# A change to a kernel

A Trainium2 kernel in raw Bass. Each change is traced through the code before it is run; then its result is given, and at the end why.

## The inputs

From the reference program:

~~~python
D_MODEL = 1024
BATCH = 1
SEQ = 2048
DEPTH = 2
DEC_BATCH = 8
DEC_SEQ = 16
PAST_LEN = 128
CHUNK = 64
N_PAST_CHUNKS = 8
PAST_BAND = N_PAST_CHUNKS * CHUNK
BAND = (N_PAST_CHUNKS + 1) * CHUNK
MIX_WIDTH = 3 * D_MODEL // 4
X_WIDTH = D_MODEL // 4
D_INNER = MIX_WIDTH + X_WIDTH
HD_A = 64
H_A = MIX_WIDTH // HD_A
REL_CLIP = 128
DK_B = 128
DV_B = 128
H_B = MIX_WIDTH // DK_B
H_X = 4
HD_X = X_WIDTH // H_X
N_MEM = 256
N_MIXERS = 2
N_A = (DEPTH + 1) // 2
N_B = DEPTH // 2
D_PROJ = 3 * MIX_WIDTH + X_WIDTH + D_INNER
EPS = 1e-6
NEG = -1e30
F32 = jnp.float32
kernel_name = 'hybrid_streaming_encoder_step'
_drawn_inputs = setup_inputs
def setup_inputs(seed: int = 0) -> dict:
    key = jax.random.key(seed)
    ks = jax.random.split(key, 18)
    band_len = min(PAST_BAND, PAST_LEN)
    def nrm(k, shape, s=1.0):
        return s * jax.random.normal(k, shape, F32)
    return {
        'x_prompt': nrm(ks[0], (BATCH, SEQ, D_MODEL)),
        'x_sample': nrm(ks[1], (DEC_BATCH, DEC_SEQ, D_MODEL)),
        'cache_a_k': nrm(ks[2], (N_A, DEC_BATCH, band_len, H_A, HD_A)),
        'cache_a_v': nrm(ks[3], (N_A, DEC_BATCH, band_len, H_A, HD_A)),
        'state_b': nrm(ks[4], (N_B, DEC_BATCH, H_B, DK_B, DV_B), 0.3),
        'cache_mem_k': nrm(ks[5], (DEPTH, DEC_BATCH, N_MEM, H_X, HD_X)),
        'cache_mem_v': nrm(ks[6], (DEPTH, DEC_BATCH, N_MEM, H_X, HD_X)),
        'mem_prompt': nrm(ks[7], (BATCH, N_MEM, D_MODEL)),
        'ln_g': 1.0 + nrm(ks[8], (DEPTH, D_MODEL), 0.02),
        'w_in': nrm(ks[9], (DEPTH, D_MODEL, D_PROJ), D_MODEL ** -0.5),
        'w_out': nrm(ks[10], (DEPTH, D_INNER, D_MODEL), D_INNER ** -0.5),
        'rel_bias_table': nrm(ks[11], (N_A, H_A, 2 * REL_CLIP + 1), 0.5),
        'lower_bounds': nrm(ks[12], (N_B, MIX_WIDTH)),
        'hgrn_norm_g': 1.0 + nrm(ks[13], (N_B, MIX_WIDTH), 0.02),
        'mem_norm_g': 1.0 + nrm(ks[14], (DEPTH, D_MODEL), 0.02),
        'w_mem_kv': nrm(ks[15], (DEPTH, D_MODEL, 2 * X_WIDTH), D_MODEL ** -0.5),
        'final_g': 1.0 + nrm(ks[16], (D_MODEL,), 0.02),
    }
def setup_inputs(seed=0):
    import zlib
    import numpy as np
    out = dict(_drawn_inputs(seed))
    spreads = {}
    factors = {'hgrn_norm_g': 6.024, 'mem_norm_g': 2.773, 'final_g': 2.858}
    for name, (base, spread) in spreads.items():
        noise = np.random.default_rng([zlib.crc32(name.encode()), seed]).standard_normal(out[name].shape)
        drawn = base * np.exp(spread * noise) if base else spread * noise
        out[name] = __import__('jax').numpy.asarray(drawn.astype(out[name].dtype))
    for name, factor in factors.items():
        out[name] = (out[name] * factor).astype(out[name].dtype)
    return out
~~~

## The kernel

This version passes the check below. Parts that the changes do not touch are left out, as marked.

~~~python
from contextlib import ExitStack
import concourse.bass as bass
from concourse import mybir
F32 = mybir.dt.float32
F32R = mybir.dt.float32r
U32 = mybir.dt.uint32
ALU = mybir.AluOpType
ACT = mybir.ActivationFunctionType
AX_X = mybir.AxisListType.X
P = 128
D = 1024
KD = D // P
# ... lines 13 to 17 left out
MIX = 768
MG = MIX // P
HA, HD = 12, 64
HX = 4
NMEM = 256
# ... lines 23 to 25 left out
BAND = 640
# ... lines 27 to 52 left out
def wait(eng, sem, value):
    if not (isinstance(value, int) and value <= 0):
        eng.wait_ge(sem, value)
# ... lines 56 to 67 left out
class Semaphores:
# ... lines 69 to 72 left out
    def __call__(self, name):
        self.held.append(self.ctx.enter_context(self.nc.semaphore(name)))
        return self.held[-1]
    def software(self, name):
        return self._software.enter_context(self.nc.semaphore(name))
# ... lines 78 to 87 left out
        first = [n for n in numbers if n - 1 not in numbers]
# ... lines 89 to 94 left out
        for out, src in self.loads:
            sp.dma_start(out, src).then_inc(self.sem, 16)
    def wait(self, eng):
        eng.wait_ge(self.sem, 16 * len(self.loads))
# ... lines 99 to 109 left out
class Early:
    COUNT, TILES = 5, [TS, 0, 1, 2, 3]
# ... lines 112 to 114 left out
        self.first = Ahead(sem, "pj1_first0")
        self.first.buf = sb_far("pj1_wraw0", [P, KD, 2 * P])
        self.first.loads = [(self.first.buf[:], w_in[1].rearrange("(k p) (c n) -> c p k n", p=P, n=2 * P)[ORDER[0]])]
# ... lines 118 to 142 left out
    RING = 5
# ... lines 144 to 150 left out
        self.vring = sb("pb_v", [P, self.RING, MIX])
        self.raw = [sb(f"pb_raw{i}", [P, KD, P])[:] for i in range(2)]
        self.q = sb("pb_q0", [P, MG, P])
        self.xq = sb("pb_xq0", [P, 2, P])
# ... lines 155 to 171 left out
        for part, at in ((half, 511), (new, 639)):
# ... lines 173 to 181 left out
        for at, to, src, done in ((0, self.raw[0], part(mk, 0, 0), self.s_raw[0]), (1, self.raw[1], part(mk, 0, 1), self.s_raw[0]),
                                  (2, self.vspare[:, 0], part(mv, 0, 0), self.s_val[0]),
                                  (3, self.vspare[:, 1], part(mv, 0, 1), self.s_val[0]),
                                  (4, self.late[0], part(mk, 1, 0), self.s_raw[1]), (5, self.late[1], part(mk, 1, 1), self.s_raw[1]),
                                  (6, self.vspare[:, 2], part(mv, 1, 0), self.s_val[1]),
                                  (7, self.q[:], cols(GQ, MG), self.s_ldq), (8, self.xq[:], cols(GX, 2), self.s_ldq),
# ... lines 188 to 196 left out
        self.ins = sb("sm_in", [P, 4, MIX])
# ... lines 198 to 200 left out
        self.xq = sb("sm_xq", [P, 2, P])
# ... lines 202 to 219 left out
    def step(self, nc, dve, i):
        m, two = 1 << (i - 1), self.two
        if i == 1:
            dve.wait_ge(self.s_q1, 1)
        else:
            dve.wait_ge(self.s_st, i - 1)
            dve.wait_ge(self.s_ca, i - 1)
        n = MIX // (2 * m)
        tot = two(self.tm[m], 1)
        nc.vector.tensor_tensor(two(self.qm[2 * m], m)[:, :, 1], two(self.qm[m], m)[:, :, 1],
                                tot[:, :, 0].to_broadcast([P, n, m]), ALU.mult)
        nc.vector.tensor_tensor(two(self.km[2 * m], m)[:, :, 0], two(self.km[m], m)[:, :, 0],
                                tot[:, :, 1].to_broadcast([P, n, m]), ALU.mult)
        nc.vector.tensor_tensor(self.tm[2 * m].unsqueeze(2), tot[:, :, 0], tot[:, :, 1], ALU.mult).then_inc(self.s_st, 1)
# ... lines 234 to 292 left out
class Terms:
# ... lines 294 to 296 left out
    ON_DVE, ON_POOL = (0, 1, 3), (5, 6)
# ... lines 298 to 301 left out
        self.raw, self.first = [], []
# ... lines 303 to 347 left out
        on, done = (nc.vector, self.s_dve) if j in self.ON_DVE else (nc.gpsimd, self.s_pool)
# ... lines 349 to 370 left out
        elif j in self.PLAIN:
# ... lines 372 to 399 left out
def hybrid_encoder(nc, x_prompt, x_sample, cache_a_k, cache_a_v, state_b, cache_mem_k, cache_mem_v, mem_prompt,
# ... lines 401 to 404 left out
    with top, nc.allow_non_contiguous_dma(reason="channel vectors onto partitions, and the small bias table"):
        def dram(name, shape):
            return nc.dram_tensor(name, shape, F32, kind="Internal").ap()
        def sb_in(ctx):
            return lambda name, shape, dt=F32: ctx.enter_context(nc.sbuf_tensor(name, shape, dt))
        def sb_far_in(ctx):
            return lambda name, shape, dt=F32: ctx.enter_context(nc.sbuf_tensor(name, shape, dt, side="right"))
        def ps_in(ctx):
            return lambda name, shape, dt=F32: ctx.enter_context(nc.psum_tensor(name, shape, dt))
# ... lines 414 to 507 left out
def begin(nc, sem, sb_in, ps_in, v, x, w, x_of, keep):
# ... lines 509 to 511 left out
    RING, PIECES, PER = 5, 8, 2
# ... lines 513 to 530 left out
        at = max(0, 2 * (s - 1))
# ... lines 532 to 535 left out
    with ExitStack() as ctx:
        sb, ps = sb_in(ctx), ps_in(ctx)
# ... lines 538 to 545 left out
        TP = [[ps(f"bg_tp{i}{h}", [P, 512]) for h in range(2)] for i in range(2)]
        KV = [ps(f"bg_kv{i}", [P, 512]) for i in range(4)]
        with nc.Block() as block:
            @block.sync
            def _(sp):
                def load(s):
                    if s >= RING:
                        sp.wait_ge(s_tp, 2 * (s - RING) + 2)
                    if is_mem(s):
                        t = mem_rows(s)
                        src = v["mem_prompt"][0, t * P:(t + 1) * P]
                    else:
                        src = x_of(order[s])
# ... lines 559 to 775 left out
def project(nc, l, sem, ps_in, v, x, w, x_of, proj, keep, room, early, samp, opening):
    ident, g_ln, neg_half = v["ident"], v["g_ln"], v["neg_half"]
    ALL, TILES = PASSES * STEPS, 4 * (PASSES - 1)
# ... lines 779 to 793 left out
        at = (i - 1) % 2 * P + (SHALF if i < 3 else 0)
# ... lines 795 to 815 left out
    with ExitStack() as ctx:
        ps = ps_in(ctx)
# ... lines 818 to 831 left out
        TP = ps(f"pj{l}_tp", [P, 512])
        SPACE = [B76[:, 0], B76[:, 1], B1[:], B52[:, 1], B4[:], B52[:, 0], TP[:], B3[:]]
        BANK = [B1[:], B52[:, 1], B4[:], B52[:, 0], B3[:], B76[:, 1], B76[:, 0]]
# ... lines 835 to 853 left out
        with nc.Block() as block:
# ... lines 855 to 972 left out
            def _(act):
                def copy(step):
                    q, j = divmod(step, TERMS)
                    n = x.width(q // WPAIRS)
                    act.wait_ge(s_mm, step + 1)
                    if j == 0:
                        if q >= NOUT:
                            act.wait_ge(s_st[q % NOUT], stored(q - NOUT))
                        nc.scalar.copy(halves(q, 0, 0, "both"), twice(BANK[0][:, 0:n], n)).then_inc(s_cp, 1)
                    else:
                        row, h = (1, 0) if j == 1 else (0, 1)
                        nc.scalar.copy(half(q, row, h), BANK[j][:, 0:n]).then_inc(s_cp, 1)
# ... lines 985 to 1060 left out
            def _(dve):
                def combine(step):
# ... lines 1063 to 1065 left out
                    if j == 2:
                        dve.wait_ge(s_cp, 3 * q + 2)
                        to, what, op = halves(q, 0, 0, "down"), twice(BANK[2][:, 0:n], n), ALU.add
                    if j == 3:
                        dve.wait_ge(s_cp, 3 * q + 3)
                        dve.wait_ge(s_cb, 4 * q + 1)
                        to, what, op = halves(q, 0, 0, "both"), B52[:, :, 0:n], ALU.subtract
                    if j == 4:
                        dve.wait_ge(s_cb, 4 * q + 2)
                        to, what, op = halves(q, 0, 1, "down"), twice(BANK[4][:, 0:n], n), ALU.add
                    if j == 6:
                        dve.wait_ge(s_cb, 4 * q + 3)
                        to, what, op = halves(q, 0, 0, "both"), B76[:, :, 0:n], ALU.add
# ... lines 1079 to 1239 left out
class Next:
    MASKED, BLK = 6, P // 4
# ... lines 1242 to 1247 left out
        self.xq = sb("hg_xq", [P, 2, P])
# ... lines 1249 to 1259 left out
        for buf, src in ((self.q, self.cols(proj, GQ, MG, t)), (self.f, self.cols(proj, GK, MG, t)), (self.k, self.cols(kgate, 0, MG, t))):
# ... lines 1261 to 1265 left out
def sample_mix(nc, sem, sb_in, sb_far_in, ps_in, v, o_s, woh, wol, wor, samp, ahead):
# ... lines 1267 to 1275 left out
    s_ti, s_ia, s_tk, s_ka, s_kt, s_ke = (sem(f"sm_{n}") for n in ("ti", "ia", "tk", "ka", "kt", "ke"))
    s_sc, s_mn, s_exp, s_xt, s_xp, s_pv = (sem(f"sm_{n}") for n in ("sc", "mn", "exp", "xt", "xp", "pv"))
    s_qz, s_kz, s_o, s_kv, s_dec, s_new = (sem(f"sm_{n}") for n in ("qz", "kz", "o", "kv", "dec", "new"))
    s_sq, s_ms, s_rs, s_rx, s_wh, s_wl, s_wlp = (sem(f"sm_{n}") for n in ("sq", "ms", "rs", "rx", "wh", "wl", "wlp"))
    with ExitStack() as ctx:
        sb, ps = sb_in(ctx), ps_in(ctx)
# ... lines 1282 to 1286 left out
        raw, xq = samp.raw, samp.xq
# ... lines 1288 to 1296 left out
        mn, tot, rx = (sb(f"sm_{n}", [P, HX]) for n in ("mn", "tot", "rx"))
        qz = [sb(f"sm_qz{i}", [P, SB * P]) for i in range(2)]
        seen = sb("sm_se", [P, HX, 512])
        se = [seen[:, u] for u in range(HX)]
# ... lines 1301 to 1304 left out
        X = [XA[:, 512 * i:512 * (i + 1)] for i in range(4)]
        TP = [ps(f"sm_TP{i}", [P, 512]) for i in range(2)]
# ... lines 1307 to 1317 left out
        with nc.Block() as block:
# ... lines 1319 to 1376 left out
            def _(pe):
# ... lines 1378 to 1391 left out
                def six(src, s_done):
                    for c in range(2):
                        for h, hs, at in heads_of(c):
                            ins = nc.tensor.transpose(TP[c][:, at], src[:, hs], ident[:])
                    ins.then_inc(s_done, 1)
# ... lines 1397 to 1408 left out
                def scores(u):
                    if u == 0:
                        pe.wait_ge(s_lx, 16)
                        pe.wait_ge(s_ke, SB)
                        pe.wait_ge(s_cp, 2 * (LEVELS - 1))
                    if u == 2:
                        pe.wait_ge(s_cp, 2 * LEVELS)
                    g, po = u // 2, HD * (u % 2)
                    for qd in range(QUADS):
                        rows = slice(QR * qd, QR * (qd + 1))
                        ins = nc.tensor.matmul(score_bank(u)[rows, :], xq[po:po + HD, g, rows],
                                               kT[qd // 2][po:po + HD, g, 512 * (qd % 2):512 * (qd % 2 + 1)], start=True, stop=True)
                    ins.then_inc(s_sc, 1)
# ... lines 1422 to 1502 left out
            def _(dve):
# ... lines 1504 to 1559 left out
                for h in range(MG):
                    if h + 2 < MG:
                        spread_queries(h + 2)
                    if h == MG - 1:
                        dve.wait_ge(s_sq, MG)
                        nc.vector.tensor_scalar(ms[:], ssq[:], 1.0 / P, EPS, ALU.mult, ALU.add).then_inc(s_ms, 1)
                        dve.wait_ge(s_exp, HX)
# ... lines 1567 to 1583 left out
            def _(act):
                def keys_copy(b):
                    act.wait_ge(s_kt, b + 1)
                    nc.scalar.copy(kT[b // 4][:, :, 2 * P * (b % 4):2 * P * (b % 4 + 1)], TP[b % 2][:].rearrange("p (g n) -> p g n", g=2)).then_inc(s_ke, 1)
                def six_copy(dst, s_turned, s_done):
                    act.wait_ge(s_turned, 1)
                    for c in range(2):
                        nc.scalar.copy(dst[:, 384 * c:384 * c + 384], TP[c][:, 0:384]).then_inc(s_done, 1)
                def exp(u):
                    act.wait_ge(s_mn, u + 1)
                    nc.scalar.activation(se[u][:], se[u][:], ACT.Exp, bias=mn[:, u:u + 1], scale=-1.0,
                                         accum_out=tot[:, u:u + 1]).then_inc(s_exp, 1)
                def probs(u):
                    act.wait_ge(s_xt, u + 1)
                    nc.scalar.copy(pt[u][:], TP[u % 2][:]).then_inc(s_xp, 1)
# ... lines 1599 to 1609 left out
                def weights_high(r):
                    k = ROWS[r]
                    act.wait_ge(s_lw[r], 16)
                    act.wait_ge(s_sc, HX)
# ... lines 1614 to 1638 left out
def prompt_band(nc, l, sem, sb_in, sb_far_in, ps_in, v, early, opening):
    ident, proj, mem_kT, mem_v, seqmask = (v[n] for n in ("ident", "proj", "mem_kT", "mem_v", "seqmask"))
    PAIRS, RING, LOW = KD, Opening.RING, 3
    TILES = NT + 1
    U_ALL = TILES * PAIRS
# ... lines 1644 to 1646 left out
    s_sc, s_min, s_exp, s_rs, s_tp, s_eva, s_evd, s_pv, s_gr = (
        sem(f"pb_{n}") for n in ("sc", "min", "exp", "rs", "tp", "eva", "evd", "pv", "gr"))
    s_tv, s_va, s_vd, s_y, s_yh, s_yl, s_op, s_xadd, s_bias, s_rb = (
        sem(f"pb_{n}") for n in ("tv", "va", "vd", "y", "yh", "yl", "op", "xadd", "bias", "rb"))
    s_kt, s_kea, s_ked, s_tk, s_tka, s_tkd, s_off, s_wl, s_wh = (
        sem(f"pb_{n}") for n in ("kt", "kea", "ked", "tk", "tka", "tkd", "off", "wl", "wh"))
    s_ldk, s_ldx = ([sem(f"pb_{n}{i}") for i in range(2)] for n in ("ldk", "ldx"))
    s_ldq, s_ldv, s_ldg = ([first, sem(f"pb_{n}1")] for n, first in (("ldq", opening.s_ldq), ("ldv", opening.s_ldv), ("ldg", opening.s_ldg)))
    s_raw = opening.s_raw + [sem(f"pb_raw{i}") for i in range(3, PAIRS)]
    s_val = opening.s_val + [sem(f"pb_val{i}") for i in range(3, PAIRS)]
# ... lines 1657 to 1661 left out
    with ExitStack() as ctx:
        sb, ps = sb_in(ctx), ps_in(ctx)
# ... lines 1664 to 1676 left out
        kring = sb("pb_k", [P, MG, RING * P])
        sb("pb_held", [P, opening.HELD])
        vring, tT = opening.vring, opening.vT
        q = [opening.q, sb("pb_q1", [P, MG, P])]
        xq = [opening.xq, sb("pb_xq1", [P, 2, P])]
        gt = [opening.gate, sb("pb_gate1", [P, KD, P])]
        xt = [sb(f"pb_x{i}", [P, D]) for i in range(2)]
        se = [[sb(f"pb_se{i}{h}", [P, BAND]) for h in range(2)] for i in range(2)]
        pt = [[sb(f"pb_pt{i}{h}", [P, BAND + (P if h else 8)]) for h in range(2)] for i in range(2)]
        mn = sb("pb_mn", [P, 4])
# ... lines 1687 to 1690 left out
        rb = [sb(f"pb_rb{i}", [P, P]) for i in range(2)]
        yh = [sb("pb_yh0", [P, KD, P], F32R), yh1]
# ... lines 1693 to 1700 stand in the diff
        kspare = kring[:, 4:6, P:RING * P].rearrange("p g (b n) -> p g b n", n=P)
        own, late = opening.raw, opening.late
        offs = xt[1][:, 0:512]
        KEYS = [own, late, [opening.k2], [own[0]], [late[0]], [vspare[:, 0]], [own[0]], [late[0]]]
        VALS = [[vspare[:, 0], vspare[:, 1]], [vspare[:, 2], kspare], [opening.v2], [own[1]], [late[1]], [vspare[:, 1]],
                [vspare[:, 2]], [own[1]]]
        TURN = [OP[:], SC[0][:, 512:1024], SC[1][:, 512:1024]]
        def turned_half(p):
            at = P + p % 2 * 2 * P
            return slice(at, at + 2 * P)
        def keys_of(p, qd):
            if p == 0:
                return kring[:, qd, P:RING * P]
            return wspare[:, qd] if p == 1 else kring[:, qd, turned_half(p)]
# ... lines 1715 to 1718 left out
        def is_cross(T, p):
            return T > 0 and p >= MG
        def group_of(T, p):
            return p if T else (p - XP) % KD
        def tiles_of(T, p):
            if T == 0:
                return 4 if p < XP else 3
            return min(T, RING) if p < MG else NMEM // P
        def low_of(n):
            return min(LOW, (n + 1) // 2)
        def step(u):
            return divmod(u, PAIRS)
# ... lines 1731 to 1734 left out
        def rounds_before(p):
            return sum(rounds(i) for i in range(p))
# ... lines 1737 to 1747 stand in the diff
        with nc.Block() as block:
            @block.sync
            def _(sp):
# ... lines 1751 to 1753 left out
                def load_queries(T):
                    sp.dma_start(q[T % 2][:], cols(GQ, MG, T)).then_inc(s_ldq[T % 2], 16)
                    sp.dma_start(xq[T % 2][:], cols(GX, 2, T)).then_inc(s_ldq[T % 2], 16)
                def load_keys(T):
                    slot = T % RING
                    sp.dma_start(kring[:, :, slot * P:(slot + 1) * P], cols(GK, MG, T)).then_inc(s_ldk[T % 2], 16)
                def load_values(T):
                    wait(sp, s_tv, T)
                    sp.dma_start(tT[:], cols(GV, MG, T)).then_inc(s_ldv[T % 2], 16)
# ... lines 1763 to 1768 left out
                def cached(bufs, src, g, s_in):
                    n = 2 * SB // len(bufs) if len(bufs) == 2 else SB
                    for i, buf in enumerate(bufs):
# ... lines 1772 to 1789 left out
                def store_values(T):
                    sp.wait_ge(s_va, T + 1)
                    sp.wait_ge(s_vd, T + 1)
# ... lines 1793 to 1797 left out
                    sp.dma_start(out, vring[:, T % RING]).then_inc(s_vo, 16)
# ... lines 1799 to 1827 left out
                sp.wait_ge(s_sc, 2 * (PAIRS - 1))
# ... lines 1829 to 1837 left out
                for T in range(2, TILES):
                    sp.wait_ge(s_sc, 2 * PAIRS * (T - 1))
                    load_queries(T)
                    load_values(T)
                    if T > RING:
                        sp.wait_ge(s_sc, 2 * (PAIRS * (T - 1) + MG))
                    load_keys(T)
                    if T == 2:
                        sp.wait_ge(s_min, 2 * PAIRS)
# ... lines 1847 to 1851 left out
                sp.wait_ge(s_min, 2 * (PAIRS * NT + MG))
# ... lines 1853 to 1867 left out
            def _(pool):
# ... lines 1869 to 1871 left out
                def spread(u):
# ... lines 1873 to 1875 left out
                    nc.gpsimd.tensor_copy(rb[u % 2][:].rearrange("p (h n) -> p h n", n=HD),
                                          rs[:, at:at + 2].unsqueeze(2).to_broadcast([P, 2, HD])).then_inc(s_rb, 1)
                for u in range(U_ALL):
# ... lines 1879 to 1883 left out
                    pool.wait_ge(s_evd, 2 * u + 2)
# ... lines 1885 to 1901 left out
            def _(pe):
                def keys_turn(p, r):
# ... lines 1904 to 1908 left out
                    for i in range(4):
                        j = 4 * r + i
                        src = KEYS[p][j // 8][:, j % 8]
                        ins = nc.tensor.transpose(TURN[n % 3][:, i * P:(i + 1) * P], src, ident[:])
                    ins.then_inc(s_kt, 1)
                def scores_sample(u, p):
                    done = rounds_before(p + 1)
                    pe.wait_ge(s_kea, (done + 1) // 2)
                    pe.wait_ge(s_ked, done // 2)
                    wait(pe, s_min, 2 * u)
                    for qd in range(QUADS):
                        rows = slice(QR * qd, QR * (qd + 1))
                        for h in range(2):
                            po = HD * h
                            if p < XP:
                                ins = nc.tensor.matmul(SC[h][rows, 0:512], xq[0][po:po + HD, p, rows], keys_of(p, qd)[po:po + HD],
                                                       start=True, stop=True)
                                if qd == QUADS - 1:
                                    ins.then_inc(s_sc, 1)
                            else:
                                nc.tensor.matmul(SC[h][rows, 0:2 * P], q[0][po:po + HD, p - XP, rows], keys_of(p, qd)[po:po + HD],
                                                 start=True, stop=True)
                    if p >= XP:
                        if p == XP:
                            pe.wait_ge(s_ldk[0], 16)
                        for h in range(2):
                            po = HD * h
                            nc.tensor.matmul(SC[h][:, 2 * P:3 * P], q[0][po:po + HD, p - XP], kring[po:po + HD, p - XP, 0:P],
                                             start=True, stop=True).then_inc(s_sc, 1)
                def scores(u):
                    T, p = step(u)
                    if p == 0:
                        pe.wait_ge(s_ldq[T % 2], 32 * (T // 2 + 1))
                        if T:
                            pe.wait_ge(s_ldk[T % 2], 16 * (T // 2 + 1))
# ... lines 1944 to 1979 stand in the diff
                    low = low_of(n)
# ... lines 1981 to 1994 stand in the diff
                    if T == 0 and p == MG + 1 and h == 0:
                        pe.wait_ge(s_va, 2)
                        pe.wait_ge(s_vd, 2)
                    for i in range(n):
# ... lines 1999 to 2004 stand in the diff
                def values_sample(p):
                    pt_of = pt[p % 2]
                    slot = p % 4 * P
                    pe.wait_ge(s_val[p], 16 * (len(VALS[p]) + (1 if p == 1 else 0)))
                    if p >= XP:
                        for h in range(2):
                            c = (p - XP) * P + h * HD
                            nc.tensor.matmul(OB[HD * h:HD * h + HD, slot:slot + P], vring[:, 0, c:c + HD], pt_of[h][:, 2 * P:3 * P],
                                             start=True, stop=False)
                    n = 4 if p < XP else 2
                    for qd in range(QUADS):
                        at = qd * QR
                        for i in range(n):
                            if p < XP:
                                j = (2 * qd + i // 2) * 2 + i % 2
                                if p == 1 and j >= 8:
                                    src = kspare[:, (j - 8) // 4, (j - 8) % 4]
                                else:
                                    src = VALS[p][j // 8][:, j % 8]
                            else:
                                src = VALS[p][0][:, 2 * qd + i]
                            for h in range(2):
                                ins = nc.tensor.matmul(OB[HD * h:HD * h + HD, slot + at:slot + at + QR], src[:, h * HD:(h + 1) * HD],
# ... lines 2028 to 2031 left out
                def values(u):
                    T, p = step(u)
                    n = tiles_of(T, p)
                    pe.wait_ge(s_eva, 2 * u + 2)
                    pe.wait_ge(s_evd, 2 * u + 2)
# ... lines 2037 to 2041 left out
                    slot = slice(p % 4 * P, (p % 4 + 1) * P)
                    for i in range(n):
                        for h in range(2):
                            rows = slice(HD * h, HD * h + HD)
                            if is_cross(T, p):
                                c = 2 * (p - MG) + h
                                val = mem_v[:, l, i, c * HD:(c + 1) * HD]
                            else:
                                val = vring[:, (T + 1 - n + i) % RING, (2 * p + h) * HD:(2 * p + h + 1) * HD]
# ... lines 2051 to 2057 stand in the diff
                    return ins
                def turn_values(T):
# ... lines 2060 to 2066 stand in the diff
                        pe.wait_ge(s_ldk[0], 16)
                        pe.wait_ge(s_va, 1)
                        pe.wait_ge(s_vd, 1)
                    else:
                        pe.wait_ge(s_eva, 2 * U_ALL)
# ... lines 2072 to 2078 stand in the diff
                        half, k = divmod(c, KD)
                        if part == 0 and k == 0:
                            wait(pe, s_xadd, 2 * job + half)
# ... lines 2082 to 2087 left out
                        cs = slice(half * 512, half * 512 + 512)
# ... lines 2089 to 2097 left out
                scores(0)
# ... lines 2099 to 2103 left out
                for p in range(PAIRS):
                    turn(p, 0)
                    if 0 < p < PAIRS - 2:
                        keys_turn(p + 2, 0)
                    scores(p + 1)
                    turn(p, 1)
                    if p + 2 < PAIRS:
# ... lines 2111 to 2114 left out
                scores(PAIRS + 1)
                for u in range(PAIRS, U_ALL, 2):
# ... lines 2117 to 2123 left out
                    if p == MG and T < NT:
                        turn_values(T + 1)
                    turn(u + 1, 1)
# ... lines 2127 to 2136 stand in the diff
            @block.vector
            def _(dve):
                def low_min(u, h):
                    T, p = step(u)
                    at = 2 * (u % 2) + h
# ... lines 2142 to 2148 stand in the diff
                    elif T == 0:
                        if p == XP and h == 0:
                            dve.wait_ge(s_sb, 32 * SB)
                        add = bias[:, 2 * (p - XP) + h, 0:SWIDE]
                    else:
# ... lines 2154 to 2160 stand in the diff
                    dve.wait_ge(s_exp, 2 * u + 2)
                    nc.vector.reciprocal(rs[:, at:at + 2], tot[:, at:at + 2]).then_inc(s_rs, 1)
                def high(u, h):
                    T, p = step(u)
                    n = tiles_of(T, p)
# ... lines 2166 to 2174 left out
                    ins.then_inc(s_evd, 1)
                def keys_high(p, r):
# ... lines 2177 to 2180 left out
                    else:
                        dve.wait_ge(s_sc, 2 * (p - 1))
                        ins = nc.vector.tensor_copy(kring[:, 2 * r:2 * r + 2, turned_half(p)],
                                                    TURN[n % 3].rearrange("p (a n) -> p a n", a=2))
                    ins.then_inc(s_ked, 1)
                def values_high(T):
# ... lines 2187 to 2193 stand in the diff
                def weights_low(i):
                    k = FIRST[i]
# ... lines 2196 to 2210 left out
                def add(job, half):
                    dve.wait_ge(s_op, 2 * job + half + 1)
                    dve.wait_ge(s_ldx[job % 2], 16 * (job // 2 + 1))
                    cs = slice(half * 512, half * 512 + 512)
                    nc.vector.tensor_tensor(xt[job % 2][:, cs], xt[job % 2][:, cs], OP[:], ALU.add).then_inc(s_xadd, 1)
                link = Chain(dve, s_off)
                link(nc.vector.tensor_reduce(par[:], seqmask[:].rearrange("p (b two) -> p two b", two=2), AX_X, ALU.add))
# ... lines 2218 to 2222 left out
                low_min(0, 0)
                low_min(0, 1)
# ... lines 2225 to 2227 left out
                for p in range(PAIRS):
                    high(p, 0)
                    inverse(p)
                    if p == 4:
                        low_part(0, 0)
                    low_min(p + 1, 0)
                    high(p, 1)
                    low_min(p + 1, 1)
                    if p + 2 < PAIRS:
                        keys_high(p + 2, 1)
                    if chunk_of(p - 1) is not None:
                        weights_low(chunk_of(p - 1))
                    if p % 4 == 3:
                        dve.wait_ge(s_pv, p + 1)
                        dve.wait_ge(s_gr, p + 1)
# ... lines 2243 to 2256 stand in the diff
                    if p == MG and T < NT:
                        values_high(T + 1)
                    if u == PAIRS:
                        weights_low(6)
                    high(u + 1, 1)
                    if p % 4 == 0:
                        low_part(T - 1 if p == 0 else T, 1 - p // 4)
# ... lines 2264 to 2271 stand in the diff
                        dve.wait_ge(s_pv, u + 2)
                        dve.wait_ge(s_gr, u + 2)
# ... lines 2274 to 2287 left out
            def _(act):
                def exp(u, h):
                    T, p = step(u)
                    at = 2 * (u % 2) + h
                    act.wait_ge(s_min, 2 * u + h + 1)
# ... lines 2293 to 2299 stand in the diff
                    T, p = step(u)
                    at = low_of(tiles_of(T, p)) * P
                    act.wait_ge(s_tp, 2 * u + h + 1)
                    nc.scalar.copy(pt[u % 2][h][:, 0:at], turned_to(u, h)[:, 0:at]).then_inc(s_eva, 1)
                def keys_low(p, r):
                    n = rounds_before(p) + r
                    act.wait_ge(s_kt, n + 1)
                    if p < XP:
                        ins = nc.scalar.copy(keys_of(p, r), TURN[n % 3])
                    else:
                        act.wait_ge(s_sc, 2 * (p - 1))
                        ins = nc.scalar.copy(kring[:, 2 * r:2 * r + 2, turned_half(p)], TURN[n % 3].rearrange("p (a n) -> p a n", a=2))
                    ins.then_inc(s_kea, 1)
                def values_low(T):
# ... lines 2314 to 2320 stand in the diff
                        act.wait_ge(s_gr, U_ALL)
                    nc.scalar.copy(dst[:, 0:384], TP[:, 0:384]).then_inc(s_tka, 1)
                def weights_high(i):
                    k = FIRST[i]
                    act.wait_ge(s_w[k], 16)
                    nc.scalar.copy(woh[:, k], wraw[:, k]).then_inc(s_wh, 1)
                def y_high(job, b):
# ... lines 2328 to 2333 left out
                    nc.scalar.copy(yh[job % 2][:, 4 * b:4 * b + 4].rearrange("p k n -> p (k n)"), y_of(y, job, b)
# ... lines 2335 to 2340 left out
                exp(0, 0)
                values_low(0)
                exp(0, 1)
                keys_out_low(0, staged)
                for p in range(PAIRS):
                    low(p, 0)
                    if p + 2 < PAIRS:
# ... lines 2348 to 2351 left out
                    exp(p + 1, 0)
                    if p == MG:
                        values_low(1)
# ... lines 2355 to 2366 stand in the diff
                    if p % 4 == 0:
                        y_high(T - 1 if p == 0 else T, 1 - p // 4)
                    if p == MG and T < NT:
                        values_low(T + 1)
                    low(u + 1, 1)
# ... lines 2372 to 2379 stand in the diff
                    keys_out_low(i + 1, pt[i][1][:] if i < 2 else q[i - 2][:].rearrange("p g n -> p (g n)"))
                early.square(nc, act, 4)
        return s_stx
def prompt_hgrn(nc, l, sem, sb_in, ps_in, v, o_s, woh, wol, wor, ahead):
    ident, proj, mem_kT, mem_v, neg_half = (v[n] for n in ("ident", "proj", "mem_kT", "mem_v", "neg_half"))
    LEVELS, MASKED, STEPS, CHUNKS, LATE, BLK = 8, Next.MASKED, 7, 2 * KD, 11, Next.BLK
# ... lines 2386 to 2393 left out
    s_tv, s_ia, s_id, s_kn, s_kna, s_knd, s_kv, s_state = (
# ... lines 2395 to 2398 left out
    s_xs, s_mn, s_exp, s_inv, s_rb, s_xt, s_xa, s_xd, s_pv, s_gm = (
        sem(f"hg_{n}") for n in ("xs", "mn", "exp", "inv", "rb", "xt", "xa", "xd", "pv", "gm"))
    with ExitStack() as ctx:
        sb, ps = sb_in(ctx), ps_in(ctx)
        q, f, k, tT, gt, xq, masks = ahead.q, ahead.f, ahead.k, ahead.vT, ahead.gate, ahead.xq, ahead.own
# ... lines 2404 to 2413 left out
        se = sb("hg_se", [P, HX * NMEM])
        pt = sb("hg_pt", [P, HX * NMEM])
        mn, tot, rs = (sb(f"hg_{n}", [P, HX]) for n in ("mn", "tot", "rs"))
# ... lines 2417 to 2425 left out
        SC = [ps(f"hg_SC{i}", [P, 512]) for i in range(3)]
        TP = ps("hg_TP", [P, 1024])
# ... lines 2428 to 2453 left out
        with nc.Block() as block:
            @block.sync
            def _(sp):
                def load_values(t):
                    wait(sp, s_tv, t)
# ... lines 2459 to 2491 left out
            def _(pool):
# ... lines 2493 to 2501 left out
                def spread(t):
                    pool.wait_ge(s_inv, t + 1)
                    wait(pool, s_kn, 2 * t)
                    nc.gpsimd.tensor_copy(rb[:], rs[:].unsqueeze(2).to_broadcast([P, HX, HD])).then_inc(s_rb, 1)
# ... lines 2506 to 2541 left out
            def _(pe):
# ... lines 2543 to 2557 left out
                def level(t, i):
# ... lines 2559 to 2567 left out
                    for h in range(MG):
# ... lines 2569 to 2573 left out
                        elif i == MASKED:
                            for b in (0, 2):
                                left, right = (slice(h * P + (b + r) * BLK, h * P + (b + r + 1) * BLK) for r in range(2))
                                ins = nc.tensor.matmul(sc[b * BLK:(b + 1) * BLK, h * BLK:(h + 1) * BLK], km[m][:, left], qm[m][:, right],
                                                       start=True, stop=True)
                        else:
                            for b in range(2):
                                left = slice(h * P + b * BLK, h * P + (b + 1) * BLK)
# ... lines 2582 to 2608 left out
                def project(job, first, last):
                    for c in range(first, last):
                        half, s = divmod(c, KD)
                        to = sum_of(job, half)
# ... lines 2613 to 2625 left out
                def cross_scores(t):
                    pe.wait_ge(s_ldq, 16 * (t + 1))
                    sc = [claim(t, ("x", c)) for c in range(2)]
                    for g in range(2):
                        for c in range(2):
                            po = HD * c
# ... lines 2632 to 2732 left out
            def _(dve):
# ... lines 2734 to 2789 left out
                def step(t, i):
                    m = 1 << (i - 1)
                    if i == 1:
                        dve.wait_ge(s_q1, t + 1)
                        wait(dve, s_ca, STEPS * t)
                    else:
                        dve.wait_ge(s_st, STEPS * t + i - 1)
                        dve.wait_ge(s_ca, STEPS * t + i - 1)
                    n = MIX // (2 * m)
                    tot_m = two(tm[m], 1)
                    nc.vector.tensor_tensor(two(qm[2 * m], m)[:, :, 1], two(qm[m], m)[:, :, 1],
                                            tot_m[:, :, 0].to_broadcast([P, n, m]), ALU.mult)
                    nc.vector.tensor_tensor(two(km[2 * m], m)[:, :, 0], two(km[m], m)[:, :, 0],
                                            tot_m[:, :, 1].to_broadcast([P, n, m]), ALU.mult)
                    nc.vector.tensor_tensor(tm[2 * m][:].unsqueeze(2), tot_m[:, :, 0], tot_m[:, :, 1], ALU.mult).then_inc(s_st, 1)
# ... lines 2805 to 2823 left out
                def inverse(t):
                    dve.wait_ge(s_exp, HX * t + HX)
                    nc.vector.reciprocal(rs[:], tot[:]).then_inc(s_inv, 1)
# ... lines 2827 to 2901 left out
            def _(act):
# ... lines 2903 to 2929 left out
                def exp(t, c):
                    act.wait_ge(s_mn, 2 * t + c + 1)
                    wait(act, s_inv, t)
                    for g in range(2):
                        h = 2 * g + c
                        nc.scalar.activation(se[:, h * NMEM:(h + 1) * NMEM], SC[bank(t, ("x", c))][:, g * NMEM:(g + 1) * NMEM], ACT.Exp,
                                             bias=mn[:, h:h + 1], scale=-1.0, accum_out=tot[:, h:h + 1]).then_inc(s_exp, 1)
# ... lines 2937 to 3000 left out
def kernel(**inputs):
# ... lines 3002 to 3007 left out
    for name in _INS:
        a = _np.ascontiguousarray(inputs[name])
        arrays[f"in_{name}_dram"] = a
        args.append(nc.dram_tensor(f"in_{name}_dram", a.shape, _mybir.dt.from_np(a.dtype), kind="ExternalInput").ap())
    for i, shape in enumerate(_OUTS):
        args.append(nc.dram_tensor(f"out_{i}_dram", shape, F32, kind="ExternalOutput").ap())
# ... lines 3014 to 3016 left out
~~~

## The check

Each version is built for the chip and then run in the instruction-level simulator with its race detector on. The run must end, and the outputs must be finite and agree with the reference within bounds. A version can fail by a data race, a semaphore race, a deadlock, NaN or inf, wrong values, a read of memory that it has not written, or a refusal by the build. The simulator fills memory that was never written with NaN and refuses most reads of bytes that still belong to an earlier tile.

## Change 1, to the kernel above

~~~diff
--- before.py
+++ after.py
@@ -1693,8 +1693,8 @@
         with ExitStack() as over:
             y = [sb_in(over)("pb_y0", [P, KD, P]), y1]
         yl = [sb("pb_yl0", [P, KD, P], F32R), yl1]
-        SC = [ps(f"pb_SC{h}", [P, 1024]) for h in range(2)]
-        TP = ps("pb_TP", [P, 1024])
+        six = ps("pb_SCTP", [P, 3, 1024])
+        SC, TP = [six[:, 0], six[:, 1]], six[:, 2]
         OB = ps("pb_OB", [P, 512])
         OP = ps("pb_OP", [P, 512])
         vspare = opening.vspare
@@ -1737,11 +1737,15 @@
         def gate_loads(job):
             return 16 * (job // 2 + 1) + (16 if job % 2 == 0 else 0)
         def turned_to(u, h):
-            return TP if u < PAIRS or u % 2 == h else SC[u % 2]
+            return TP if u < PAIRS or u % 2 and h else SC[h]
         def y_of(store, job, b):
             return store[job % 2][:, 4 * b:4 * b + 4].rearrange("p k n -> p (k n)")
-        def cross_at(p):
-            return slice(512 * (p - MG), 512 * (p - MG) + NMEM)
+        FROM = [[0, 1024], [1664, 2304]]
+        def scores_at(u, h, first, count):
+            if u < PAIRS:
+                return SC[h][:, first * P:(first + count) * P]
+            at = FROM[u % 2][h] + first * P
+            return six[:].rearrange("p a n -> p (a n)")[:, at:at + count * P]
         def chunk_of(u):
             return u - 2 if 2 <= u < 2 + KD else None
         staged = gt[1][:, 0:MG].rearrange("p g n -> p (g n)")
@@ -1944,36 +1948,32 @@
                     if T == 0:
                         scores_sample(u, p)
                         return
-                    if u % 2 == 0 and u > PAIRS:
-                        pe.wait_ge(s_eva, 2 * u - 1)
-                        pe.wait_ge(s_evd, 2 * u - 1)
+                    if u == PAIRS:
+                        pe.wait_ge(s_min, 2 * u)
+                    elif u > PAIRS + 1:
+                        pe.wait_ge(s_eva, 2 * u - 1 - u % 2)
+                        pe.wait_ge(s_evd, 2 * u - 1 - u % 2)
                         if p == 0:
                             pe.wait_ge(s_va, T + 1)
                             pe.wait_ge(s_vd, T + 1)
-                    if p == 0:
-                        pe.wait_ge(s_exp, 2 * u)
-                    elif p <= MG:
-                        pe.wait_ge(s_min, 2 * u)
                     if is_cross(T, p):
                         for h in range(2):
                             po = HD * h
-                            nc.tensor.matmul(SC[h][:, cross_at(p)], xq[T % 2][po:po + HD, p - MG],
+                            nc.tensor.matmul(scores_at(u, h, 0, NMEM // P), xq[T % 2][po:po + HD, p - MG],
                                              mem_kT[po:po + HD, l, p - MG], start=True, stop=True).then_inc(s_sc, 1)
                         return
-                    n, at, pieces = tiles_of(T, p), 0, []
-                    oldest = T + 1 - n
-                    while at < n:
-                        slot = (oldest + at) % RING
-                        size = min(2, n - at, RING - slot, 4 - at if at < 4 else 2)
-                        pieces.append((at, size, slot))
-                        at += size
-                    for i, (at, size, slot) in enumerate(pieces):
-                        for h in range(2):
-                            po = HD * h
-                            ins = nc.tensor.matmul(SC[h][:, at * P:(at + size) * P], q[T % 2][po:po + HD, p],
-                                                   kring[po:po + HD, p, slot * P:(slot + size) * P], start=True, stop=True)
-                            if i == len(pieces) - 1:
-                                ins.then_inc(s_sc, 1)
+                    n = tiles_of(T, p)
+                    oldest, at = T + 1 - n, [0, 0]
+                    while min(at) < n:
+                        h = u % 2 if at[0] == at[1] else int(at[1] < at[0])
+                        slot, left = (oldest + at[h]) % RING, 4 - (FROM[u % 2][h] // P + at[h]) % 4
+                        size = min(2, n - at[h], RING - slot, left)
+                        po = HD * h
+                        ins = nc.tensor.matmul(scores_at(u, h, at[h], size), q[T % 2][po:po + HD, p],
+                                               kring[po:po + HD, p, slot * P:(slot + size) * P], start=True, stop=True)
+                        at[h] += size
+                        if at[h] == n:
+                            ins.then_inc(s_sc, 1)
                 def turn(u, h):
                     T, p = step(u)
                     n = tiles_of(T, p)
@@ -1981,14 +1981,14 @@
                     done = 2 * u + h
                     to = turned_to(u, h)
                     pe.wait_ge(s_exp, done + 1)
-                    if h:
-                        pe.wait_ge(s_rb, u + 1)
-                    if to is not TP:
-                        pe.wait_ge(s_exp if is_cross(T, p | 1) else s_min, 2 * (u | 1) + u % 2 + 1)
-                    else:
-                        free = done if T == 0 or h == 0 else done - 2
-                        wait(pe, s_eva, free)
-                        wait(pe, s_evd, free)
+                    if T == 0:
+                        wait(pe, s_eva, done)
+                        wait(pe, s_evd, done)
+                    elif u % 2 == 0 and h:
+                        pe.wait_ge(s_exp if is_cross(T, p) else s_min, 2 * u + 3)
+                    elif h == 0 and u % 2:
+                        pe.wait_ge(s_eva, 2 * u - 1)
+                        pe.wait_ge(s_evd, 2 * u - 1)
                     if u == 0 and h == 0:
                         pe.wait_ge(s_tka, 1)
                         pe.wait_ge(s_tkd, 1)
@@ -1999,6 +1999,7 @@
                         at = i * P if i < low else 512 + (i - low) * P
                         ins = nc.tensor.transpose(to[:, at:at + P], se[u % 2][h][:, i * P:(i + 1) * P], ident[:])
                     if h:
+                        pe.wait_ge(s_rb, u + 1)
                         at = 512 + (n - low) * P
                         ins = nc.tensor.transpose(to[:, at:at + P], rb[u % 2][:], ident[:])
                     ins.then_inc(s_tp, 1)
@@ -2051,7 +2052,7 @@
                             ins = nc.tensor.matmul(OB[rows, slot], val, pt[u % 2][h][:, i * P:(i + 1) * P],
                                                    start=(i == 0), stop=(i == n - 1))
                     ins.then_inc(s_pv, 1)
-                def six(to, src):
+                def turn_six(to, src):
                     for g in range(MG):
                         at = (g % 3) * P + 512 * (g // 3)
                         ins = nc.tensor.transpose(to[:, at:at + P], src(g), ident[:])
@@ -2060,7 +2061,7 @@
                     pe.wait_ge(s_ldv[T % 2], 16 * (T // 2 + 1))
                     wait(pe, s_eva, 2 * (PAIRS * (T - 1) + MG + 1))
                     wait(pe, s_evd, 2 * (PAIRS * (T - 1) + MG + 1))
-                    six(TP if T < 2 else SC[0], lambda g: tT[:, g]).then_inc(s_tv, 1)
+                    turn_six(TP if T < 2 else SC[1], lambda g: tT[:, g]).then_inc(s_tv, 1)
                 def turn_keys(n, T):
                     slot = T % RING
                     if n == 0:
@@ -2072,7 +2073,7 @@
                         pe.wait_ge(s_evd, 2 * U_ALL)
                         pe.wait_ge(s_tka, n)
                         pe.wait_ge(s_tkd, n)
-                    six(TP, lambda g: kring[:, g, slot * P:(slot + 1) * P]).then_inc(s_tk, 1)
+                    turn_six(TP, lambda g: kring[:, g, slot * P:(slot + 1) * P]).then_inc(s_tk, 1)
                 def project(job, first, last):
                     for n in range(first, last):
                         c, part = divmod(n, 3)
@@ -2127,10 +2128,9 @@
                     project(T - 1, 6 * p + 9, 6 * p + 12)
                     if u + 2 < U_ALL:
                         scores(u + 2)
+                        scores(u + 3)
                     values(u)
                     values(u + 1)
-                    if u + 3 < U_ALL:
-                        scores(u + 3)
                 for i in range(4):
                     turn_keys(i + 1, NT - 3 + i)
                     project(NT, 12 * i, 12 * i + 12)
@@ -2142,7 +2142,7 @@
                     dve.wait_ge(s_sc, 2 * u + h + 1)
                     n = tiles_of(T, p)
                     if is_cross(T, p):
-                        nc.vector.tensor_reduce(mn[:, at:at + 1], SC[h][:, cross_at(p)], AX_X, ALU.min).then_inc(s_min, 1)
+                        nc.vector.tensor_reduce(mn[:, at:at + 1], scores_at(u, h, 0, n), AX_X, ALU.min).then_inc(s_min, 1)
                         return
                     if sampled_cross(T, p):
                         add = offs
@@ -2154,7 +2154,7 @@
                         if p == 0 and h == 0 and T <= 2:
                             dve.wait_ge(s_bias, T)
                         add = bias[:, 2 * p + h, (RING - n) * P:]
-                    nc.vector.tensor_tensor_reduce(se[u % 2][h][:, 0:n * P], SC[h][:, 0:n * P], add, 1.0, 3e38, ALU.add, ALU.min,
+                    nc.vector.tensor_tensor_reduce(se[u % 2][h][:, 0:n * P], scores_at(u, h, 0, n), add, 1.0, 3e38, ALU.add, ALU.min,
                                                    mn[:, at:at + 1]).then_inc(s_min, 1)
                 def inverse(u):
                     at = 2 * (u % 2)
@@ -2187,7 +2187,7 @@
                     dve.wait_ge(s_tv, T + 1)
                     if T == RING:
                         dve.wait_ge(s_vo, 16)
-                    nc.vector.tensor_copy(vring[:, T % RING, 384:MIX], (TP if T < 2 else SC[0])[:, 512:896]).then_inc(s_vd, 1)
+                    nc.vector.tensor_copy(vring[:, T % RING, 384:MIX], (TP if T < 2 else SC[1])[:, 512:896]).then_inc(s_vd, 1)
                 def keys_out_high(n, dst):
                     dve.wait_ge(s_tk, n + 1)
                     nc.vector.tensor_copy(dst[:, 384:MIX], TP[:, 512:896]).then_inc(s_tkd, 1)
@@ -2243,14 +2243,14 @@
                         gate(0, p // 4)
                     if p == MG:
                         values_high(1)
+                low_min(PAIRS + 1, 0)
+                low_min(PAIRS + 1, 1)
+                inverse(PAIRS)
                 for u in range(PAIRS, U_ALL, 2):
                     T, p = step(u)
-                    inverse(u)
-                    low_min(u + 1, 0)
                     high(u, 0)
-                    low_min(u + 1, 1)
+                    inverse(u + 1)
                     high(u, 1)
-                    inverse(u + 1)
                     if u == PAIRS:
                         weights_low(5)
                     high(u + 1, 0)
@@ -2264,8 +2264,10 @@
                     else:
                         add(T - 1, p // 4)
                     if u + 2 < U_ALL:
-                        low_min(u + 2, 0)
-                        low_min(u + 2, 1)
+                        for v in (u + 2, u + 3):
+                            low_min(v, 0)
+                            low_min(v, 1)
+                        inverse(u + 2)
                     if u == PAIRS:
                         weights_low(7)
                     if p % 4 == 2:
@@ -2293,7 +2295,7 @@
                     if u >= 2:
                         act.wait_ge(s_rs, u - 1)
                     n = tiles_of(T, p) * P
-                    src = SC[h][:, cross_at(p)] if is_cross(T, p) else se[u % 2][h][:, 0:n]
+                    src = scores_at(u, h, 0, NMEM // P) if is_cross(T, p) else se[u % 2][h][:, 0:n]
                     nc.scalar.activation(se[u % 2][h][:, 0:n], src, ACT.Exp, bias=mn[:, at:at + 1], scale=-1.0,
                                          accum_out=tot[:, at:at + 1]).then_inc(s_exp, 1)
                 def low(u, h):
@@ -2314,7 +2316,7 @@
                     act.wait_ge(s_tv, T + 1)
                     if T == RING:
                         act.wait_ge(s_vo, 16)
-                    nc.scalar.copy(vring[:, T % RING, 0:384], (TP if T < 2 else SC[0])[:, 0:384]).then_inc(s_va, 1)
+                    nc.scalar.copy(vring[:, T % RING, 0:384], (TP if T < 2 else SC[1])[:, 0:384]).then_inc(s_va, 1)
                 def keys_out_low(n, dst):
                     act.wait_ge(s_tk, n + 1)
                     if n:
@@ -2355,12 +2357,12 @@
                     exp(p + 1, 1)
                     if chunk_of(p) is not None:
                         weights_high(chunk_of(p))
+                exp(PAIRS + 1, 0)
+                exp(PAIRS + 1, 1)
                 for u in range(PAIRS, U_ALL, 2):
                     T, p = step(u)
                     low(u, 0)
-                    exp(u + 1, 0)
                     low(u, 1)
-                    exp(u + 1, 1)
                     if u == PAIRS:
                         weights_high(6)
                     low(u + 1, 0)
@@ -2372,8 +2374,9 @@
                     if u == PAIRS:
                         weights_high(7)
                     if u + 2 < U_ALL:
-                        exp(u + 2, 0)
-                        exp(u + 2, 1)
+                        for v in (u + 2, u + 3):
+                            exp(v, 0)
+                            exp(v, 1)
                 y_high(NT, 1)
                 for i in range(4):
                     early.square(nc, act, i)
~~~

### Trace

1. Hunks in order.
- PSUM: `SC` and `TP` become views of `six`, [P, 3, 1024] fp32. With 512 columns a bank, `SC[0]` is banks 0-1, `SC[1]` banks 2-3 and `TP` banks 4-5 (numbered inside `six`).
- `turned_to`: for u >= PAIRS, even units use `SC[0]`, `SC[1]`; odd units use `SC[0]`, `TP`. `cross_at` goes; `FROM` and `scores_at` arrive.
- `scores`: new waits on `s_min`, `s_eva`, `s_evd`; new piece loop that alternates h, with `s_sc` incremented when a head ends.
- `turn`: new waits; the `s_rb` wait moves in front of the rb transpose.
- `six` helper renamed `turn_six`; turned values go to `SC[1]` from T = 2.
- PE loop: `scores(u + 3)` moves before `values(u)`.
- - DVE: `low_min` reads `scores_at`; both low_min of a pair and the even unit's inverse are issued one pair ahead; `values_high` reads `SC[1]`.
- ACT: `exp` reads `scores_at` for cross units; both exps of a pair run ahead; `values_low` reads `SC[1]`.

2. Space and the name. The old tensors took 4 + 4 + 4 KiB per partition; `six` takes 12 KiB. The total is unchanged. The local function `six` would have shadowed the tensor inside the PE body, and it is renamed to `turn_six`, with its two uses shown. Closed.

3. Regions at n = 5. Even h0 is columns 0-640 (banks 0, 1). Even h1 is 1024-1664 (banks 2, 3). Odd h0 is 1664-2304 (banks 3, 4). Odd h1 is 2304-2944 (banks 4, 5). No bytes overlap, but banks 3 and 4 are shared. Does one matmul cross a bank? Odd h0 starts at tile 13: `left` = 4 - 13 % 4 = 3, then at tile 15 `left` = 1, then 4. Odd h1 starts at tile 18 with `left` = 2. Pieces end at banks. The cross score of 256 columns at 1664 ends at 1920, and at 2304 ends at 2560. Closed.

4. Turn waits. `turn(u, 1)`, u even, writes 1024-1408 and 1536-1920, over odd h0's scores from 1664. It waits `2 * u + 3` on `s_min`, or `s_exp` for cross, which is the count for (u+1, 0) if counts follow h. `turn(u, 0)`, u odd, writes `SC[0]`; `pe.wait_ge(s_eva, 2 * u - 1)` and its `s_evd` twin cover the evacuation of (u-1, 0). `turn(u, 1)`, u odd, writes `TP` after `s_exp` 2u+2, so both heads' scores were consumed. These close, with the `s_sc` count still to be tested.

5. First trip of `scores`, u = 8 (T = 1, p = 0, n = 1). PE waits `s_min` 16. `u % 2` is 0, so h = 0 writes 0-128, at = [1, 0], and `s_sc` goes to 17. Then h = int(0 < 1) = 1 writes 1024-1152, and `s_sc` goes to 18. `low_min(8, 0)` waits 17 and `low_min(8, 1)` waits 18. Counts and heads agree.

6. `scores(9)`, p = 1, n = 1. Neither `u == PAIRS` nor `u > PAIRS + 1` holds, so no wait stands in it. It touches bank 4, last used by `turn(7, 1)`. `values(7)` waits `s_eva` 16 and `s_evd` 16; its call lies in left-out lines, but the printed DVE wait `s_pv` at p = 7 needs it before u = 8's pair. That question rests on an unseen line and is not held as a fault.

7. Order inside `scores(9)`. With at = [0, 0], `h = u % 2` gives 1. `size` is 1, so the first matmul writes head 1 at 2304-2432; at[1] == n, and `ins.then_inc(s_sc, 1)` takes `s_sc` from 18 to 19. Only then does h = int(1 < 0) = 0, and the second matmul writes head 0 at 1664-1792, taking `s_sc` to 20.

8. Who reads head 0? `low_min(PAIRS + 1, 0)` has u = 9, h = 0: `dve.wait_ge(s_sc, 2 * u + h + 1)` is a wait for 19. It then reads `scores_at(9, 0, 0, 1)`, columns 1664-1792. The value 19 is reached by head 1's matmul, not head 0's. Matmuls complete in program order, so 19 says nothing of the later head 0 matmul. Could another wait cover it? DVE's earlier printed waits are for units up to 8, and `s_pv` up to 8; none depends on `scores(9)` head 0. `low_min(9, 1)`, which waits 20, comes after. The read of head 0 and its PE write are unordered. DVE would read PSUM bank 3 while PE may be writing it.

9. Does this heal for later units? T = 4, n = 5: oldest is 0, slots 0 to 4. For odd u the pieces go h1 to 2, h0 to 2, h1 to 4, h0 to 3, h0 to 5, h1 to 5. Head 0 ends first there, so the count is right. T = 5: oldest is 1, slots 1, 2, 3, 4, 0. Head 0 goes to 2, to 3 (`left` = 1), to 4 (`RING - slot` = 1), then 5. Sequence: h1 2, h0 2, h1 4, h0 3, h0 4, then equal at 4 so h1 5 increments first, then h0 5. DVE may read head 0's fifth tile at 2176 before it is written. The fault recurs.

10. Bank 3 between pairs. `scores(u + 2)` is followed at once by `scores(u + 3)`. For the odd one, 2v - 1 - v % 2 with v = u + 3 is 2u + 4, the evacuation of (u+1, 1). Nothing waits for `low_min(u + 2, 1)`, which at n = 5 reads 1536-1664 in bank 3, while PE writes 1664 and up in the same bank. The Trainium skill's PSUM page says two engines in one bank and quadrant at once raise a collision even at disjoint columns. This is a second unordered pair, from T = 4 on; starting with head 1 only delays it.

11. Deadlock. ACT runs `exp(9, 0)` before `low(8, 0)`; it waits `s_rs` >= 8, from `inverse(7)`, which DVE issues earlier. DVE runs both `low_min(9, *)` before `inverse(8)`; they need `scores(9)`, issued before `turn(8, 0)`. `turn(8, 1)` needs `s_min` 19, which DVE issues before `high(8, 0)`. `inverse(u + 1)` needs `s_exp` 2u+4, issued before `low(u, 0)`. No cycle appears.

12. Reuse of `se` and turned values. `low_min(u + 3, h)` rewrites `se[1]` after `scores(u + 3)`, which PE issues after `turn(u + 1, 1)`. `turn_values` writes `SC[1]` after `s_eva` 2u+2 for u at MG, and by then `turn(u, 1)` had waited `s_exp` 2u+3 for the cross scores in bank 3. At the next p == 0, `pe.wait_ge(s_va, T + 1)` and the `s_vd` wait guard the rewrite. Closed.

13. Weighing. The earliest fault is at u = 9: `s_sc` 19 comes from head 1 while `low_min(9, 0)` takes it as head 0's. Missing order is certain on every schedule, though a late DVE could still read right values. All increments of `s_sc` come from one engine in order, so this is a data race rather than a semaphore race. The bank 3 overlap of step 10 is a further one of the same kind. The forecast is a data race on PSUM.

Verdict before the run: it fails with a data race (chance of passing: 5 in 100).

### Result

The version failed with a data race.

~~~text
PsumBankConflict: PSUM bank conflict (core 0): DVE READ(pb_SCTP) and the earlier PE WRITE(pb_SCTP) both use PSUM bank 3, partitions 0-31, and nothing orders them: the earlier instruction is PE instruction #5307 and engine DVE is only synchronized with PE instructions through #5306.
Prior Instruction I-12644 :  PE Matmult out=[dt.float32@pb_SCTP_set+1664:[[3072, 128], [1, 128]]] in=[dt.float32@pb_k_set+768:[[3840, 64], [1, 128]], dt.float32@pb_q1_set+128:[[768, 64], [1, 128]]] start_tensor_calc=True stop_tensor_calc=True tile_size=(64, 128) tile_position=(0, 0)  update:S[pb_sc]++1
Current Instruction I-17818 : DVE TENSOR_TENSOR_REDUCE_ADD_MIN wait:S[pb_sc]>=19 out=[dt.float32@pb_se10_set:[[640, 128], [1, 128]], dt.float32@pb_mn_set+2:[[4, 128], [1, 1]]] in=[dt.float32@pb_SCTP_set+1664:[[3072, 128], [1, 128]], dt.float32@pb_bias_set+1792:[[7680, 128], [1, 128]], 300000000000000000000000000000000000000, 1] isa_opcode=174 verify=True op_name=TENSOR_TENSOR_REDUCE_ADD_MIN rd1_en=True subdim=0 shape=CustomDveShape.TTSS imm2=0.0 row=1 perf_max=0 stateful=False 
~~~

## Trying a fix

Steps 7 and 8 found this: PE #5307 is head 0's matmul at column 1664, while `S[pb_sc]>=19` covers only #5306, head 1's. A repair must let DVE wait for both heads of an odd unit. Step 10's bank 3 pair needs an `s_min` wait.

~~~diff
--- before.py
+++ after.py
@@ -1969,4 +1969,6 @@
                         slot, left = (oldest + at[h]) % RING, 4 - (FROM[u % 2][h] // P + at[h]) % 4
                         size = min(2, n - at[h], RING - slot, left)
+                        if n == RING and u % 2 and h == 0 and at[0] == 0:
+                            pe.wait_ge(s_min, 2 * u)
                         po = HD * h
                         ins = nc.tensor.matmul(scores_at(u, h, at[h], size), q[T % 2][po:po + HD, p],
@@ -2140,5 +2142,5 @@
                     T, p = step(u)
                     at = 2 * (u % 2) + h
-                    dve.wait_ge(s_sc, 2 * u + h + 1)
+                    dve.wait_ge(s_sc, 2 * u + (2 if u > PAIRS and u % 2 else h + 1))
                     n = tiles_of(T, p)
                     if is_cross(T, p):
~~~

Count 2u+2 covers both heads whichever ends first, and also head 1's writes in the shared bank 4. At five tiles, `s_min` 2u puts the read of the even unit's last tile before head 0 enters bank 3. DVE issues those minima without needing `values(u)`, so no cycle appears. No space changes. The remaining risk is a further bank overlap, or a wait in left-out lines, that the first fault hid. Chance of passing: 80 in 100.

The patched version failed with a data race.

~~~text
PsumBankConflict: PSUM bank conflict (core 0): PE WRITE(pb_SCTP) and the earlier PE WRITE(pb_SCTP) both use PSUM bank 4, partitions 0-31, and nothing orders them: the earlier instruction is PE instruction #5738 and engine PE is only synchronized with PE instructions through #5730. PSUM collision: two Tensor Engine matmuls from different row tiles (stationary operands at SBUF partitions 64 and 0, tiling mode 64x128) write the same PSUM bank quadrant (partitions 0-127 and 0-127) without ordering. The PE array runs different row tiles of one tiling mode concurrently; on trn2 this is NRT error 1004 (PSUM_COLLISION) at 4 or more fp32 columns per matmul and silently wrong sums at 1-2 columns. Order the two with a semaphore wait, or put them on different banks. (neuron-cc's scheduler fences such pairs, in a pass concourse does not run; Tile serializes the accesses to each PSUM bank.)
[cut]
~~~

### A second try, on top of the first

The first fault is gone; another one that it hid now shows. Matmuls with stationary operands at SBUF partitions 64 and 0 write bank 4; the earlier is #5738, while PE is synchronized only through #5730. The tail is cut. In an odd unit head 1 starts at 2304, so its first two tiles fill bank 4. Head 0 starts at 1664, so its tiles 3 and 4 start at 2048, in bank 4 too. That begins at n = 4, where the loop writes head 0's tile 3 with no wait. Queue order does not separate row tiles. A repair has to supply a completion wait there. Finishing head 1 first lets its `s_sc` increment serve, at n = 5 as well, without a new semaphore. Even units share no bank between heads.

~~~diff
--- before.py
+++ after.py
@@ -1966,9 +1966,11 @@
                     oldest, at = T + 1 - n, [0, 0]
                     while min(at) < n:
-                        h = u % 2 if at[0] == at[1] else int(at[1] < at[0])
+                        h = int(at[1] < n) if u % 2 else int(at[1] < at[0])
                         slot, left = (oldest + at[h]) % RING, 4 - (FROM[u % 2][h] // P + at[h]) % 4
                         size = min(2, n - at[h], RING - slot, left)
                         if n == RING and u % 2 and h == 0 and at[0] == 0:
                             pe.wait_ge(s_min, 2 * u)
+                        if u % 2 and h == 0 and at[0] == 3:
+                            pe.wait_ge(s_sc, 2 * u + 1)
                         po = HD * h
                         ins = nc.tensor.matmul(scores_at(u, h, at[h], size), q[T % 2][po:po + HD, p],
~~~

Head 1 now always ends first in an odd unit and brings `s_sc` to 2u+1, so that wait orders all its bank 4 writes before head 0's tile 3. `left` makes every piece list stop at 3. DVE still waits for 2u+2. PE waits only on its own earlier matmul, so no cycle arises. Even head 1 and odd head 0 in bank 3 are ordered by `s_min` 2u. A later hidden conflict remains the main risk. Chance of passing: 84 in 100.

The patched version passed the check.

The run confirms the patched version; it was not run on a chip. The patch cures the fault. It gives up the alternation of heads in odd units, and in odd cross units the head 0 minimum waits for both heads needlessly. "first two tiles fill bank 4": they fill its upper half. "tiles 3 and 4 start at 2048": tile 4 starts at 2176. "every piece list stop at 3": head 1's can go 2, 4. "Head 1 now always ends first in an odd unit": in an odd cross unit the loop `for h in range(2)` still ends head 0 first. "must let DVE wait for both heads": for the reported read, letting head 0 end first would also do. "has to supply a completion wait": different banks would do too. The `s_min` wait was not tested alone.

## Why change 1 failed

A count on a shared semaphore stands for the instruction that raises it, and `low_min` takes odd counts for head 0. Before the change each piece ran `for h in range(2)`, so head 0 ended first, and each head had two banks of its own. Those separate banks also kept DVE's reads of one head clear of PE's writes to the other.

The second fault has another rule, which the second run's message states with two cures, a semaphore wait or different banks: matmuls from different row tiles of one tiling mode may run concurrently, so two of them may not write one bank and quadrant without ordering. The Trainium skill's PSUM page says the same. The heads sit on partitions 0-63 and 64-127. With separate banks they could run side by side. The packed `FROM` let an odd unit's heads meet in bank 4.

A chip is exposed too: the PSUM page says hardware does not arbitrate an overlap of PE and DVE in a bank and quadrant, raises `PSUM_COLLISION`, and mostly returns wrong data to readers. A stale read is also possible. Whether the timing hits at this unit was not run.

The trace in hindsight. The forecast was right, and steps 7 and 8 decided it.

Step 3 noted that banks 3 and 4 are shared and closed after checking only bytes and bank edges. It missed that two row tiles write bank 4, the fault that the second run showed.

Step 9 is false in "T = 4, n = 5: oldest is 0": `min(T, RING)` gives n = 4, oldest 1. "Head 0 ends first there" is false too: head 1 reaches 4 while head 0 is at 2. Its T = 5 sequence is right.

Step 10 is false in "from T = 4 on": n = 5 starts at T = 5, and at T = 4 even head 1 ends at 1536, inside bank 2. Its second fault stands from T = 5 by the code, though no run reported it; the patched version waits for `s_min` there.

Step 6 rested on left-out lines.

To carry over. When a change reorders producers that share one counting semaphore, recount which instruction makes each value that a consumer waits for, starting with the shortest trip (here one tile). Where packed PSUM regions share a bank, check order by bank and quadrant as well as by columns, also between two matmuls of different row tiles.
